# A change to a kernel

A Trainium2 kernel in Tile for eight cores. Each change is traced through the code before it is run; then its result is given, and at the end why.

## The inputs

From the reference program:

~~~python
D_MODEL = 1024
BATCH = 1
SEQ = 256
DEPTH = 2
CTX_LEN = 256
GRID_W = 64
EPS = 1e-6
A_HEADS = 4
A_QK = 128
A_V = 256
A_WIDTH = A_HEADS * A_V
A_CHUNK = 64
F_BIAS_LO = 3.0
F_BIAS_HI = 6.0
B_HEADS = 8
B_QK = 64
B_V = 128
B_WIDTH = B_HEADS * B_V
B_QBLOCK = 128
ROPE_AXIS_DIM = B_QK // 2
ROPE_THETA = 10000.0
C_GROUPS = 4
C_GROUP_DIM = 256
C_WIDTH = C_GROUPS * C_GROUP_DIM
N_BRANCH = 3
COL_SIZES = (
    A_HEADS * A_QK, A_HEADS * A_QK, A_WIDTH, 4 * A_HEADS, A_WIDTH, A_WIDTH,
    B_HEADS * 2 * B_QK, B_HEADS * 2 * B_QK, B_WIDTH, B_WIDTH,
    C_WIDTH, C_WIDTH,
    N_BRANCH * D_MODEL,
)
D_IN = 2 * A_HEADS * A_QK + 3 * A_WIDTH + 4 * A_HEADS + 4 * B_HEADS * B_QK + 2 * B_WIDTH + 2 * C_WIDTH + N_BRANCH * D_MODEL
kernel_name = "hybrid_mlstm_diffattn_fourier_prefix_block"
_drawn_inputs = setup_float32
def setup_float32(seed: int = 0) -> dict:
    key = jax.random.key(0)
    ks = jax.random.split(key, 24)
    f32 = jnp.float32
    nrm = lambda k, shape, s: jax.random.normal(k, shape, f32) * s
    f_base = jnp.linspace(F_BIAS_LO, F_BIAS_HI, A_HEADS, dtype=f32)
    zeros_h = jnp.zeros((A_HEADS,), f32)
    b_if = jnp.concatenate([zeros_h, f_base, zeros_h, f_base])[None, :] + nrm(ks[8], (DEPTH, 4 * A_HEADS), 0.1)
    return {
        "x": nrm(ks[0], (BATCH, SEQ, D_MODEL), 1.0),
        "c": nrm(ks[1], (BATCH, D_MODEL), 1.0),
        "ctx": nrm(ks[2], (BATCH, CTX_LEN, D_MODEL), 1.0),
        "c_ctx": nrm(ks[3], (D_MODEL,), 1.0),
        "norm_w": 1.0 + nrm(ks[4], (DEPTH, D_MODEL), 0.02),
        "w_ada": nrm(ks[5], (DEPTH, D_MODEL, 3 * D_MODEL), 0.5 * D_MODEL ** -0.5),
        "b_ada": nrm(ks[6], (DEPTH, 3 * D_MODEL), 0.02),
        "w_in": nrm(ks[7], (DEPTH, D_MODEL, D_IN), D_MODEL ** -0.5),
        "b_if": b_if,
        "a_norm_w": 1.0 + nrm(ks[9], (DEPTH, A_WIDTH), 0.02),
        "q_norm_w": 1.0 + nrm(ks[10], (DEPTH, B_QK), 0.02),
        "k_norm_w": 1.0 + nrm(ks[11], (DEPTH, B_QK), 0.02),
        "lambda_q1": nrm(ks[12], (DEPTH, B_QK), 0.1),
        "lambda_k1": nrm(ks[13], (DEPTH, B_QK), 0.1),
        "lambda_q2": nrm(ks[14], (DEPTH, B_QK), 0.1),
        "lambda_k2": nrm(ks[15], (DEPTH, B_QK), 0.1),
        "subln_w": 1.0 + nrm(ks[16], (DEPTH, B_V), 0.02),
        "w_a_out": nrm(ks[17], (DEPTH, A_WIDTH, D_MODEL), A_WIDTH ** -0.5),
        "w_b_out": nrm(ks[18], (DEPTH, B_WIDTH, D_MODEL), B_WIDTH ** -0.5),
        "w_c_out": nrm(ks[19], (DEPTH, C_WIDTH, D_MODEL), C_WIDTH ** -0.5),
        "w_out": nrm(ks[20], (DEPTH, D_MODEL, D_MODEL), D_MODEL ** -0.5),
    }
def setup_float32(seed=0):
    import zlib
    import numpy as np
    out = dict(_drawn_inputs(seed))
    spreads = {}
    factors = {'norm_w': 8.0,
     'b_ada': 2.995,
     'a_norm_w': 8.0,
     'q_norm_w': 8.0,
     'k_norm_w': 8.0,
     'lambda_q1': 8.0,
     'lambda_k1': 6.671,
     'lambda_q2': 6.597,
     'lambda_k2': 8.0,
     'subln_w': 8.0}
    for name, (base, spread) in spreads.items():
        noise = np.random.default_rng([zlib.crc32(name.encode()), seed]).standard_normal(out[name].shape)
        drawn = base * np.exp(spread * noise) if base else spread * noise
        out[name] = jnp.asarray(drawn.astype(out[name].dtype))
    for name, factor in factors.items():
        out[name] = (out[name] * factor).astype(out[name].dtype)
    return out
def setup_inputs():
    return {k: jnp.asarray(v).astype(jnp.bfloat16) for k, v in setup_float32(0).items()}
~~~

## The kernel

This version passes the check below. Parts that the changes do not touch are left out, as marked.

~~~python
import math
import einops
import ml_dtypes
import numpy as np
import concourse.bass as bass
from concourse import mybir
F32 = mybir.dt.float32
F16 = mybir.dt.float16
BF = mybir.dt.bfloat16
I32 = mybir.dt.int32
ALU = mybir.AluOpType
ACT = mybir.ActivationFunctionType
AX = mybir.AxisListType
EPS = 1e-6
GROUPS = [list(range(8))]
O_AQ, O_AK, O_AV, O_AG, O_AO, O_AZ = 0, 512, 1024, 2048, 2064, 3088
O_BQ, O_BK, O_BV, O_BZ, O_CU, O_CZ, O_MG = 4112, 5136, 6160, 7184, 8208, 9232, 10256
def input_shard_spec():
    s = ("core_a", "core_b", "hbm")
    return {
        "w_a_out": (None, None, s),
        "w_b_out": (None, None, s),
        "w_c_out": (None, None, s),
        "w_out": (None, None, s),
        "a_norm_w": (None, s),
        "w_ada": (None, None, s),
        "b_ada": (None, s),
    }
def _consts():
# ... lines 30 to 44 left out
    C, S = np.cos(ang) / 16, np.sin(ang) / 16
# ... lines 46 to 55 left out
class _Tile:
    def __init__(self, pool, shape, dt, name, tag, bufs, dyn, psum):
        self.pool, self.shape, self.dt, self.name, self.tag, self.bufs = pool, shape, dt, name, tag, bufs
        self.dyn, self.psum = dyn, psum
        self.real, self.ops, self.acc = None, [], []
        n = int(np.prod(shape[1:]))
        self.sh = np.broadcast_to(np.arange(n).reshape([1] + list(shape[1:])), shape)
    def __getitem__(self, i):
        return _AP(self, [], self.sh, self.dt)[i]
class _AP:
    def __init__(self, root, chain, sh, dt):
        self.root, self.chain, self.sh, self.dt = root, chain, sh, dt
    def _n(self, op, sh, dt=None):
        return _AP(self.root, self.chain + [op], sh, dt or self.dt)
    def __getitem__(self, i):
        t = i if isinstance(i, tuple) else (i,)
        u = tuple(slice(0, x.size) if isinstance(x, bass.DynSlice) else x for x in t)
        return self._n(("__getitem__", (i,), {}), self.sh[u])
    def rearrange(self, pat, **kw):
        return self._n(("rearrange", (pat,), kw), einops.rearrange(self.sh, pat, **kw))
    def unsqueeze(self, a):
        return self._n(("unsqueeze", (a,), {}), np.expand_dims(self.sh, a))
    def to_broadcast(self, shape):
        return self._n(("to_broadcast", (shape,), {}), np.broadcast_to(self.sh, shape))
    def bitcast(self, dt):
        return self._n(("bitcast", (dt,), {}), self.sh, dt)
    def span(self):
        x = self.sh[:1]
        return int(x.min()), int(x.max())
    def free(self):
        return int(np.prod(self.sh.shape[1:]))
    def get(self):
        r = self.root
        if r.real is None:
# ... lines 90 to 94 left out
            r.real = r.pool.tile(r.shape, r.dt, **kw)
# ... lines 96 to 101 left out
class _Pool:
    def __init__(self, rec, pool, bufs=1, dyn=False, psum=False):
        self.rec, self.pool, self.bufs, self.dyn, self.psum = rec, pool, bufs, dyn, psum
    def tile(self, shape, dt, name, tag=None, bufs=None):
        t = _Tile(self.pool, list(shape), dt, name, tag or name, bufs, self.dyn, self.psum)
        self.rec.add_tile(t, bufs or self.bufs)
        return t
# ... lines 109 to 111 left out
    def __init__(self, rec, eng, nc_eng):
        self.rec, self.eng, self.e = rec, eng, nc_eng
    def __getattr__(self, meth):
        def f(*a, **kw):
            return self.rec.add(self.eng, self.e, meth, a, kw)
        return f
def _aps(a, kw):
    outs, ins = [], []
    for i, x in enumerate(a):
        if isinstance(x, _AP):
            (outs if i == 0 else ins).append(x)
    for k, x in kw.items():
        if isinstance(x, _AP):
            (outs if k in ("out", "accum_out") else ins).append(x)
    return outs, ins
class _Rec:
    SERVES = {"exp": ("exp", "both"), "tanh": ("exp",), "ln": ("ln", "both"), "pre": ("both",)}
    LAT = {"PE": 130, "ACT": 190, "DVE": 130, "POOL": 150, "SP": 0}
# ... lines 130 to 142 left out
    def add_tile(self, t, bufs):
        key = (id(t.pool), t.tag)
        t.key = key
        t.prev = None
        if t.dyn:
            self.caps[key] = bufs
            return
        l = self.tags.setdefault(key, [])
        if len(l) >= bufs:
            t.prev = l[-bufs]
        l.append(t)
# ... lines 154 to 210 left out
    def add(self, eng, e, meth, a, kw):
        after = kw.pop("after", ())
# ... lines 213 to 222 left out
        if meth == "dma_start":
# ... lines 224 to 227 left out
            if outs:
# ... lines 229 to 232 left out
                def run():
                    op.hold = e.dma_start(**{k: r(v) for k, v in kw.items()})
                    if prev is not None:
                        self.tc.add_manual_dep(op.hold.ins if hasattr(op.hold, "ins") else op.hold, (prev.hold.ins if hasattr(prev.hold, "ins") else prev.hold).name,
                                               mybir.DependencyInfo(mybir.DependencyClass.Sync, mybir.DependencyReason.DATA), reason="queue depth")
# ... lines 238 to 257 left out
        def run():
            d, s = dst.get(), src.get()
            with tc.collective(replica_groups=GROUPS, shared_outs=[d], sems=1, stream=stream) as c:
                (rv,) = c.sems
                c.remote_dma_broadcast_einops(d, s, remote_sem=rv, repeat=pat)
                c.wait_inc(rv, 16, acquire=[d])
        op.run = run
        self._link(op, [dst], [src])
    def gap(self, o, s):
        return 0 if (s.eng == o.eng and (o.eng == "PE" or (o.eng == "SP" and s is not o.dep))) else o.lat
    def schedule(self):
# ... lines 269 to 271 left out
        for o in ops:
            o.npred = len(o.preds)
            for q in o.preds:
                q.succs.append(o)
        wire = lambda o: (650 if o.kind == "ag" else 0) + o.nbytes / (350.0 if o.kind == "ag" or getattr(o, "wide", False) else 180.0)
        for o in reversed(ops):
            o.prio = max([s.prio + self.gap(o, s) + (0 if s.eng == o.eng == "SP" and s is not o.dep else wire(o)) for s in o.succs] + [wire(o)]) + o.cost
            o.prio = max(o.prio, o.bonus) + o.extra + (1250 if o.kind == "dma" else 0)
        engs = ("PE", "ACT", "DVE", "POOL", "SP")
        free = dict.fromkeys(engs, 0.0)
# ... lines 282 to 303 left out
        while len(done) < len(ops):
            while unsched[up] in done:
                up += 1
            top = unsched[up].prio
            best = None
            for e in engs:
# ... lines 310 to 313 left out
                for o in cs:
                    r = max(o.ready, free[e])
                    ok = True
                    for t in o.tiles:
                        if t.dyn and t not in open_:
                            s = slots[t.key]
                            if not s:
                                ok = False
                                break
                            r = max(r, min(s))
                            if t.psum and sum(x <= r for x in s) <= 2 and o.prio < top - 4000:
                                ok = False
                                break
                    if ok:
                        lst.append((r, o))
                if not lst:
                    continue
                t0 = min(r for r, _ in lst)
                r, o = max(((r, o) for r, o in lst if r <= t0 + 40), key=lambda z: z[1].prio - (1300 if (z[1].tab and tab not in self.SERVES[z[1].tab]) else 0))
                if best is None or r < best[0]:
                    best = (r, o)
# ... lines 335 to 339 left out
            for t in o.tiles:
                if t.dyn and t not in open_:
                    s = slots[t.key]
                    ok = [x for x in s if x <= r]
                    ok = max(ok) if ok else min(s)
                    if t.psum and e == "PE" and t.dt == F32 and t.shape[0] == 128 and int(np.prod(t.shape[1:])) >= 128:
                        ok, warm = min(s), t
                        since = max(ok, free[e])
                    s.remove(ok)
                    open_.add(t)
            c = o.cost
            if e == "PE":
                t = since if warm is not None else r
                w = min(256, int(np.prod(warm.shape[1:]))) if warm is not None else 0
                while t > 24000 and t + 250 < r:
                    n = int((t + 8600) / 3413.33)
                    while tick < n:
                        streak = streak + 1 if count >= 3060 else 0
                        count = 0.0
# ... lines 359 to 362 left out
                n = int((r + 8600) / 3413.33)
                while tick < n:
                    streak = streak + 1 if count >= 3060 else 0
                    count = 0.0
# ... lines 367 to 369 left out
                count += o.cols[0]
            if o.tab and tab not in self.SERVES[o.tab]:
                c += 1300
                tab = self.SERVES[o.tab][0]
            free[e] = r + c
            if e == "PE": self.pe.append((o, r, c))
            if o.nbytes:
                st = max(free[e] + (1250 if o.kind == "dma" else 0), dma_free)
                dma_free = st + wire(o)
                o.fin = dma_free
# ... lines 380 to 386 left out
            for t in o.tiles:
                left[t] -= 1
                tend[t] = max(tend.get(t, 0), o.fin + o.lat)
                if left[t] == 0 and t.dyn:
                    slots[t.key].append(tend[t])
            for s in o.succs:
                s.ready = max(s.ready, free[e] if (s.eng == e == "SP" and s is not o.dep) else o.fin + self.gap(o, s))
                s.npred -= 1
                if s.npred == 0:
                    cand[s.eng].append(s)
        self.span = max(o.fin for o in ops)
        import collections as _c
        mm = _c.OrderedDict()
        for r, o in [z for z in out if not isinstance(z[1], tuple)]:
# ... lines 401 to 404 left out
            else:
                mm[k][2] = max(mm[k][2], o.fin); mm[k][3] += o.cost
        for n, a, b, c in mm.values(): print("MODEL", n, a, b, c)
        print("MODELSPAN", self.span)
        for o, r, c in self.pe: print("MPE", r, c, self.outs_of[o].name)
        return [o for _, o in out]
    def pad(self, tile, n):
        o = tile[:]
        if len(tile.shape) == 3:
            o = o.rearrange("p a b -> p (a b)")
        lhsT, rhs = self.padding
        self.nc.tensor.matmul(o[:, 0:n].get(), lhsT=lhsT.get(), rhs=rhs[:, 0:n].get(), start=True, stop=True)
    def emit(self):
        order = self.schedule()
        E = mybir.EngineType
        with self.tc.manual_schedule(engines={E.PE, E.Activation, E.DVE, E.Pool, E.SP}):
            for o in order:
                if isinstance(o, tuple):
                    self.pad(*o)
                else:
                    o.run()
def kernel(tc, ins, outs):
    with tc.sbuf_pool(name="cst", bufs=1) as cp, tc.sbuf_pool(name="wts", bufs=1) as wp, \
            tc.sbuf_pool(name="wk", bufs=1) as kp, tc.sbuf_pool(name="rot", bufs=2) as rp, \
            tc.psum_pool(name="ps", bufs=8) as pp:
        K = _Kernel(tc, ins, outs, cp, wp, kp, rp, pp)
        K.run()
        K.rec.padding = (K.id16b[:], K.neg[:])
        with tc.nc.allow_non_contiguous_dma(reason="small columns"):
            K.rec.emit()
class _Kernel:
    def __init__(self, tc, ins, outs, cp, wp, kp, rp, pp):
        self.tc, self.nc, self.ins, self.outs = tc, tc.nc, ins, outs
        nc = self.nc
        self.rec = R = _Rec(tc)
        self.cp, self.wp, self.kp = _Pool(R, cp), _Pool(R, wp), _Pool(R, kp)
        self.rp, self.pp = _Pool(R, rp, 2, True), _Pool(R, pp, 8, True, True)
        self.V, self.A, self.G = _Eng(R, "DVE", nc.vector), _Eng(R, "ACT", nc.scalar), _Eng(R, "POOL", nc.gpsimd)
        self.T, self.SY = _Eng(R, "PE", nc.tensor), _Eng(R, "SP", nc.sync)
        self.pid = nc.partition_id()
        self.head = self.pid // 2
        self.par = self.pid % 2
    def ps(self, shape, dt=F32):
        return self.pp.tile(shape, dt, name="ps", tag="ps")
    def stt(self, out, in0, sc, in1, op0, op1, **kw):
        return self.V.scalar_tensor_tensor(out, in0, sc, in1, op0, op1, **kw)
    def f1k(self):
        return self.rp.tile([128, 256], F32, name="f1k", tag="f1k", bufs=6)
    def rsqrt(self, dst, v, n, nm):
        V, stt = self.V, self.stt
        if n <= 2:
            self.G.tensor_tensor(dst, v, self.mh[:, 0:n], ALU.pow)
            return
        t = self.rp.tile([128, 16], I32, name="nwt_i")
        y = self.rp.tile([128, 16], F32, name="nwt_y")
        a = self.rp.tile([128, 16], F32, name="nwt_a")
        V.tensor_scalar(t[:, :n], v.bitcast(I32), 1, None, ALU.logical_shift_right)
        V.tensor_scalar(y[:, :n].bitcast(I32), t[:, :n], -1.0, 1597463007.0, ALU.mult, ALU.add)
        for it in range(2):
            o = dst if it == 1 else y[:, :n]
            stt(a[:, :n], y[:, :n], -0.5, y[:, :n], ALU.mult, ALU.mult)
            V.tensor_tensor(a[:, :n], a[:, :n], v, ALU.mult)
            stt(o, a[:, :n], 1.5, y[:, :n], ALU.add, ALU.mult)
    def allgather(self, dst, src, stream, pat="R p f -> S p R f", extra=0):
        self.rec.extra = extra
        self.rec.add_ag(dst, src, stream, pat)
        self.rec.extra = 0
    def load_late(self, l, part):
        src = self.ins["w_in"][l].rearrange("(k p) c -> p k c", p=128)
        for nm, off in (("cz", O_CZ), ("bz", O_BZ), ("az", O_AZ), ("ao", O_AO), ("mg2", O_MG + 2048), ("mg1", O_MG + 1024), ("mg0", O_MG))[4 * part:4 + 3 * part]:
            t = self.wp.tile([128, 8, 128], BF, name=f"w_{nm}{l}")
            self.SY.dma_start(out=t[:], in_=src[:, :, bass.ds(self.pid * 128 + off, 128)])
            self.W[l][nm] = t
    def load_w(self, l, mid=None):
        nc, SY, wp, ins, pid, head = self.nc, self.SY, self.wp, self.ins, self.pid, self.head
        src = ins["w_in"][l].rearrange("(k p) c -> p k c", p=128)
        W = {}
        def one(nm, offs):
            t = wp.tile([128, 8, 128 * len(offs)], BF, name=f"w_{nm}{l}", tag=f"w_{nm}{l}")
            for i, off in enumerate(offs):
                SY.dma_start(out=t[:, :, i * 128:(i + 1) * 128], in_=src[:, :, bass.ds(off, 128)])
            W[nm] = t
        qk = wp.tile([128, 8, 260], BF, name=f"w_qk{l}")
        g = wp.tile([128, 8, 16], BF, name=f"w_g16{l}")
# ... lines 489 to 503 left out
        t = wp.tile([128, 8, 256], BF, name=f"w_cu{l}")
# ... lines 505 to 507 left out
    def load_consts(self):
        nc, SY, cp, kp, ins, pid, par, dr = self.nc, self.SY, self.cp, self.kp, self.ins, self.pid, self.par, self.dr
        anw = cp.tile([128, 2], BF, name="anw")
        sub = cp.tile([128, 2], BF, name="sub")
        f32 = cp.tile([128, 642], F32, name="c_f32")
        SY.dma_start(out=f32[:], in_=dr["f32"][:, :])
        self.tri = f32[:, 0:384]
        self.rope = f32[:, 384:640].rearrange("p (a i x) -> p a i x", a=2, i=2)
        prm = {}
        for key, n in (("q_norm_w", 64), ("k_norm_w", 64), ("lambda_q1", 64), ("lambda_k1", 64), ("lambda_q2", 64), ("lambda_k2", 64), ("b_if", 16)):
            t = cp.tile([128, 2, n], BF, name="b_" + key)
            SY.dma_start(out=t[:], in_=ins[key].rearrange("(o l) c -> o l c", o=1).to_broadcast([128, 2, n]))
            prm[key] = t
        self.rm = f32[0:8, 640:642]
        sel = cp.tile([72, 1024], F16, name="c_sel")
        SY.dma_start(out=sel[:], in_=dr["sel"][:, :])
        self.sel = sel
        self.r3 = cp.tile([72, 128], BF, name="r3")
        self.G.memset(self.r3[:], 0.0)
        self.neg = cp.tile([128, 256], BF, name="neg16")
        SY.dma_start(out=self.neg[:], in_=dr["neg"][:, :])
        f16 = cp.tile([128, 1152], F16, name="c_f16")
# ... lines 530 to 532 left out
        self.ch = cp.tile([128, 4, 128], F16, name="c_ch")
# ... lines 534 to 538 left out
        self.xo = kp.tile([128, 4, 128], BF, name="xo", tag="D12")
        SY.dma_start(out=self.xo[:, 0:2, :], in_=ins["ctx"][0].rearrange("(t p) d -> p t d", p=128)[:, :, bass.ds(pid * 128, 128)])
        SY.dma_start(out=self.xo[:, 2:4, :], in_=ins["x"][0].rearrange("(t p) d -> p t d", p=128)[:, :, bass.ds(pid * 128, 128)])
    def gate_on(self, nm, ap):
        t = self.cp.tile([128, 2], ap.dt, name="on_" + nm)
        self.SY.dma_start(out=t[:], in_=ap)
    def load_wo(self, l):
        t = self.wp.tile([128, 4, 8, 128], BF, name=f"wo{l}")
        for i, nm in enumerate(("w_c_out", "w_b_out", "w_a_out", "w_out")):
            self.SY.dma_start(out=t[:, i, :, :], in_=self.ins[nm][l].rearrange("(k p) c -> p k c", p=128))
        self.WO[l] = t
    def load_ada(self, l):
        w = self.wp.tile([128, 8, 384], BF, name=f"wada{l}", tag="wada")
        src = self.ins["w_ada"][l].rearrange("(p k) c -> p k c", k=8)
        for h in range(2):
            self.SY.dma_start(out=w[:, 4 * h:4 * h + 4, :], in_=src[:, 4 * h:4 * h + 4, :])
        self.wada[l] = w
    def loads(self):
        nc, SY, cp, kp, ins, pid, par = self.nc, self.SY, self.cp, self.kp, self.ins, self.pid, self.par
# ... lines 558 to 561 left out
        self.mh = cp.tile([128, 2], F32, name="mh")
        self.G.memset(self.mh[:], -0.5)
        self.cc2 = cp.tile([128, 2, 8], BF, name="cc2")
        SY.dma_start(out=self.cc2[:, 0, :], in_=ins["c"][0].rearrange("(p k) -> p k", k=8))
        SY.dma_start(out=self.cc2[:, 1, :], in_=ins["c_ctx"][:].rearrange("(p k) -> p k", k=8))
        self.bada = cp.tile([128, 2, 3], BF, name="bada")
        nw16 = cp.tile([16, 128], BF, name="nw16")
        SY.dma_start(out=nw16[:], in_=ins["norm_w"].rearrange("l (k p) -> (l k) p", p=128))
        self.nw16 = nw16
        id32 = cp.tile([128, 128], F32, name="id32")
        SY.dma_start(out=id32[:], in_=dr["id32"][:, :])
        self.id32 = id32
        self.xt = []
        for nm, i in (("ctx", 0), ("x", 1)):
            t = kp.tile([128, 2, 1024], BF, name=f"xt{i}", tag=f"yaA{i}")
# ... lines 577 to 587 left out
    def cond_pre(self):
        V, A, cp = self.V, self.A, self.cp
        cf = cp.tile([128, 2, 8], F32, name="cf")
        V.tensor_copy(cf[:], self.cc2[:])
        th = cp.tile([128, 2, 8], F32, name="cth")
        A.activation(th[:], cf[:], ACT.Tanh, scale=0.5)
        self.tanh_end = th[:]
        self.stt(th[:], th[:], 1.0, cf[:], ALU.add, ALU.mult)
        V.tensor_scalar(th[:], th[:], 0.5, None, ALU.mult)
        sc4 = cp.tile([128, 8, 4], F16, name="sc4")
        V.tensor_copy(sc4[:, :, 0:2], th[:].rearrange("p j k -> p k j"))
        V.tensor_tensor(sc4[:, :, 2:4], th[:].rearrange("p j k -> p k j"), sc4[:, :, 0:2], ALU.subtract)
        self.sc4 = sc4
        self.badaf = cp.tile([128, 2, 3], F32, name="badaf")
        V.tensor_copy(self.badaf[:], self.bada[:])
        self.nwf = cp.tile([128, 2, 8], F32, name="nwf")
        nwc = cp.tile([16, 128], F32, name="nwc")
        V.tensor_copy(nwc[:], self.nw16[:])
        pn = self.ps([128, 16])
        self.T.transpose(pn[:], nwc[:], self.id32[0:16, 0:16])
        V.tensor_copy(self.nwf[:].rearrange("p l k -> p (l k)"), pn[:])
        self.AB, self.GT, self.own = [None] * 2, [None] * 2, [None] * 2
    def cond(self, l):
        V, cp, T = self.V, self.cp, self.T
# ... lines 612 to 615 left out
        mt = cp.tile([128, 3, 2], F32, name="mt")
        own = cp.tile([128, 3, 2], F32, name=f"own{l}")
# ... lines 618 to 620 left out
        g = cp.tile([128, 8, 3, 2], F32, name=f"ada{l}")
# ... lines 622 to 625 left out
        ab = cp.tile([128, 8, 4], F32, name=f"ab{l}")
# ... lines 627 to 630 left out
        gt = cp.tile([128, 2], F32, name=f"gt{l}")
        V.tensor_scalar(gt[:], flat[:, bass.ds(self.pid * 2 + 32, 2)], 0.5, None, ALU.mult)
        self.GT[l] = gt
    def small_params(self, l):
        V, A, G, cp, rp, P_, stt = self.V, self.A, self.G, self.cp, self.rp, self.prm, self.stt
        li = 0.8 - 0.6 * math.exp(-0.3 * l)
        pr = cp.tile([128, 2, 64], F32, name="lampr")
        G.tensor_tensor(pr[:, 0, :], P_["lambda_q1"][:, l, :], P_["lambda_k1"][:, l, :], ALU.mult)
        G.tensor_tensor(pr[:, 1, :], P_["lambda_q2"][:, l, :], P_["lambda_k2"][:, l, :], ALU.mult)
        sm = cp.tile([128, 2], F32, name="lamsm")
        V.tensor_reduce(sm[:], pr[:], AX.X, ALU.add)
        ex = cp.tile([128, 2], F32, name="lamex")
        A.activation(ex[:], sm[:], ACT.Exp)
        lm = cp.tile([128, 4], F32, name=f"lam{l}")
        lam = cp.tile([128, 2], F32, name="lamv")
# ... lines 646 to 651 left out
        P = {"lm": lm}
        wq = cp.tile([128, 2, 2, 64], F32, name="wqk")
# ... lines 654 to 657 left out
        ws = cp.tile([128, 4, 64], F32, name="wqs")
# ... lines 659 to 661 left out
        cw = cp.tile([128, 2, 4, 64], F32, name="cw")
        sw = cp.tile([128, 2, 4, 64], F32, name="sw")
# ... lines 664 to 667 left out
        aw = cp.tile([128, 2], F32, name=f"aw{l}")
# ... lines 669 to 671 left out
        bif = cp.tile([128, 4], F32, name=f"bif{l}")
# ... lines 673 to 675 left out
    def h0_stats(self):
        V, A, kp, rp = self.V, self.A, self.kp, self.rp
        self.dhl = []
        for H in range(2):
            ssq = kp.tile([128, 2], F32, name=f"ssq{H}")
            scr2 = kp.tile([128, 2, 1024], BF, name=f"scr{H}", tag=f"ycA{H}")
# ... lines 682 to 688 left out
            rstd = kp.tile([128, 2], F32, name=f"rstd{H}")
            self.rsqrt(rstd[:], ssq[:], 2, "x")
            d = kp.tile([128, 2, 2, 128], BF, name=f"dhl{H}", tag=f"D1{H}")
            for j in range(2):
                d32 = rp.tile([128, 128], F32, name="d32")
# ... lines 694 to 697 left out
    def h0(self):
        V, A, G, T, kp = self.V, self.A, self.G, self.T, self.kp
        self.hhi = [[None] * 8, [None] * 8]
        self.hlo = [[None] * 8, [None] * 8]
        AB = self.AB[0]
        for H in range(2):
            q = 1 - H
            lo8 = kp.tile([128, 8, 256], F16, name=f"hlo{H}", tag=f"ybA{H}")
            for k in range(8):
# ... lines 707 to 710 left out
                hi = kp.tile([128, 256], F16, name=f"hhi{H}{k}")
# ... lines 712 to 717 left out
    def residual0(self):
        id16b = self.cp.tile([128, 128], BF, name="id16b")
        self.id16b = id16b
        self.V.tensor_copy(id16b[:], self.id32[:])
    def xres0(self):
        self.xres = []
        for H in range(2):
            p = self.ps([128, 256], BF)
            for j in range(2):
                self.T.transpose(p[:, j * 128:(j + 1) * 128], self.xo[:, H * 2 + j, :], self.id16b[:])
            t = self.kp.tile([128, 256], F32, name=f"xres{H}")
            self.A.copy(t[:], p[:])
            self.xres.append(t)
    def h1(self, H):
        V, A, T, kp, rp = self.V, self.A, self.T, self.kp, self.rp
        xall, ssqa = self.xall[H], self.ssqa[H]
        sq1 = kp.tile([128, 2], F32, name=f"ssq{H}")
        V.tensor_reduce(sq1[:], ssqa[:].rearrange("p r f -> p f r"), AX.X, ALU.add)
        V.tensor_scalar(sq1[:], sq1[:], 1.0 / 1024, EPS, ALU.mult, ALU.add)
        rstd = kp.tile([128, 2], F32, name=f"rstd{H}")
        self.rsqrt(rstd[:], sq1[:], 2, "x")
        rb = self.ps([128, 256])
        for j in range(2):
            d32 = rp.tile([128, 128], F32, name="d32")
# ... lines 742 to 744 left out
        rbs = kp.tile([128, 256], F32, name=f"rbs{H}", tag=f"y2{H}")
        A.copy(rbs[:], rb[:])
        for k in range(8):
            u = self.f1k()
            (self.G if k in (3, 5, 7) else V).tensor_tensor(u[:], xall[:, k, :], rbs[:], ALU.mult)
            hi = kp.tile([128, 256], F16, name=f"hhi{H}{k}")
# ... lines 751 to 754 left out
            self.hhi[H][k] = hi
    def proj_tok(self, p, i, w, lo=False):
        H, c = i // 2, slice((i % 2) * 128, (i % 2) * 128 + 128)
        for k in range(8):
            self.T.matmul(p, lhsT=self.hhi[H][k][:, c], rhs=w(k), start=k == 0, stop=(k == 7 and not lo))
        if lo:
            for k in range(8):
                self.T.matmul(p, lhsT=self.hlo[H][k][:, c], rhs=w(k), start=False, stop=k == 7)
    def proj_T(self, l, name, H, lo=False):
        p = self.ps([128, 256])
        w = self.W[l][name]
        for k in range(8):
            self.T.matmul(p[:], lhsT=w[:, k, :], rhs=self.hhi[H][k][:], start=k == 0, stop=(k == 7 and not lo))
        if lo:
            for k in range(8):
                self.T.matmul(p[:], lhsT=w[:, k, :], rhs=self.hlo[H][k][:], start=False, stop=k == 7)
        return p
    def qk_gates(self, l, H):
        V, A, G, T, kp, rp = self.V, self.A, self.G, self.T, self.kp, self.rp
        W, P = self.W[l], self.P[l]
        first = l == 0
        L = self.L
        if H == 0:
            L["gat"] = kp.tile([128, 2, 8], F32, name="gat")
# ... lines 779 to 784 left out
        sqb = kp.tile([128, 2, 4], F32, name=f"sqb{H}")
# ... lines 786 to 788 left out
        for j in range(2):
# ... lines 790 to 802 left out
            t = kp.tile([128, 256], F32, name=f"qk32{i}")
# ... lines 804 to 810 left out
        rsb = kp.tile([128, 2, 4], F32, name=f"rsb{H}")
        self.rsqrt(rsb[:].rearrange("p j g -> p (j g)"), sb, 8, "b")
        dtq = F32 if first else F16
        idq = self.id32 if first else self.id16
        pT = self.ps([128, 2, 256], dtq)
        for j in range(2):
            r1 = self.f1k()
            o = kp.tile([128, 256], dtq, name=f"qkn{j}")
# ... lines 819 to 827 left out
            V.tensor_tensor(o[:, c].rearrange("p (g x) -> p g x", x=64), r1[:, c].rearrange("p (g x) -> p g x", x=64),
                            rsb[:, j, g0:4].unsqueeze(2).to_broadcast([128, ng, 64]), ALU.mult)
            for a in range(g0 // 2, 2):
                T.transpose(pT[:, a, j * 128:(j + 1) * 128], o[:, a * 128:(a + 1) * 128], idq[:])
        a0 = g0 // 2
        hi = kp.tile([128, 2, 256], F16, name=f"qkh{H}")
        A.copy(hi[:, a0:2, :], pT[:, a0:2, :])
        L["qkh"][H] = hi
        if first:
            lo = kp.tile([128, 2, 256], F16, name=f"qkl{H}")
            V.tensor_tensor(lo[:], pT[:], hi[:], ALU.subtract)
            L["qkl"][H] = lo
    def akq(self, l, H):
        V, A, kp = self.V, self.A, self.kp
        first, L = l == 0, self.L
        for nm, sc in (("ak", 1.0), ("aq", 128 ** -0.5)):
            if H == 0 and nm == "aq" and not first:
                continue
            p = self.proj_T(l, nm, H, lo=first)
            hi = kp.tile([128, 256], F16, name=f"{nm}h{H}")
            A.activation(hi[:], p[:], ACT.Copy, scale=sc)
            L[f"{nm}h{H}"] = hi
            if first:
                lo = kp.tile([128, 256], F16, name=f"{nm}l{H}")
                self.stt(lo[:], p[:], sc, hi[:], ALU.mult, ALU.subtract)
                L[f"{nm}l{H}"] = lo
    def vals(self, l, H):
        p = self.ps([128, 2, 256])
        for j in range(2):
            self.proj_tok(p[:, j, :], H * 2 + j, lambda k: self.W[l]["v"][:, k, :])
        t = self.kp.tile([128, 2, 2, 129], F16, name=f"vt{H}")
        self.A.copy(t[:, :, :, 0:128], p[:].rearrange("p j (a x) -> p j a x", a=2))
        self.G.memset(t[:, :, 0, 128:129], 1.0)
        self.L[f"vt{H}"] = t
    def gates(self, l):
        V, A, G, T, kp, stt = self.V, self.A, self.G, self.T, self.kp, self.stt
        tri, id32, rm = self.tri, self.id32, self.rm
        L = self.L
        ig, fg = L["gat"][:, 0, :], L["gat"][:, 1, :]
        A.preload_act_table_set("natural_log_exp_and_others", after=[self.tanh_end])
        na = kp.tile([128, 8], F32, name="g_na")
        stt(na[:], fg, -1.0, fg, ALU.mult, ALU.min)
        ex = kp.tile([128, 8], F32, name="g_ex")
        A.activation(ex[:], na[:], ACT.Exp)
        A.activation(ex[:], ex[:], ACT.Ln, bias=1.0)
        lf = kp.tile([128, 2, 4], F32, name="g_lf")
        stt(lf[:].rearrange("p d j -> p (d j)"), fg, 0.0, ex[:], ALU.min, ALU.subtract)
        pre = kp.tile([128, 2, 4], F32, name="g_pre")
        G.memset(pre[:, :, 0:1], 0.0)
        V.tensor_copy(pre[:, :, 1:2], lf[:, :, 0:1])
        V.tensor_tensor(pre[:, :, 2:3], lf[:, :, 0:1], lf[:, :, 1:2], ALU.add)
        V.tensor_tensor(pre[:, :, 3:4], pre[:, :, 2:3], lf[:, :, 2:3], ALU.add)
        pb = self.ps([128, 8])
        for d in range(2):
            T.matmul(pb[:, d * 4:d * 4 + 4], lhsT=tri[:, d * 128:(d + 1) * 128], rhs=lf[:, d, :], start=True, stop=False)
            T.matmul(pb[:, d * 4:d * 4 + 4], lhsT=tri[:, 256:384], rhs=pre[:, d, :], start=False, stop=True)
        bc = kp.tile([128, 2, 8], F32, name="g_bc")
        V.tensor_tensor(bc[:, 0, :], ig, pb[:], ALU.subtract)
        V.tensor_copy(bc[:, 1, :], pb[:])
        pt = self.ps([8, 256])
        T.transpose(pt[:, 0:128], bc[:, 0, :], id32[:])
        T.transpose(pt[:, 128:256], bc[:, 1, :], id32[:])
        cr = kp.tile([8, 256], F32, name="g_cr")
        V.tensor_copy(cr[:], pt[:])
        m1 = kp.tile([8, 128], F32, name="g_m1")
        m2 = kp.tile([8, 128], F32, name="g_m2")
        V.tensor_tensor_scan(m1[:], cr[:, 0:128], cr[:, 0:128], -3.0e38, ALU.max, ALU.max)
        V.tensor_tensor_scan(m2[:, ::-1], cr[:, 0:128][:, ::-1], cr[:, 0:128][:, ::-1], -3.0e38, ALU.max, ALU.max)
        pm = self.ps([8, 16])
        T.transpose(pm[0:1, 0:8], m1[:, 127:128], id32[0:8, 0:8])
        px = kp.tile([1, 2, 4], F32, name="g_px")
        tm = pm[0:1, 0:8].rearrange("p (d j) -> p d j", d=2)
        G.memset(px[:, :, 0:1], -3.0e38)
        V.tensor_copy(px[:, :, 1:2], tm[:, :, 0:1])
        V.tensor_tensor(px[:, :, 2:3], px[:, :, 1:2], tm[:, :, 1:2], ALU.max)
        V.tensor_tensor(px[:, :, 3:4], px[:, :, 2:3], tm[:, :, 2:3], ALU.max)
        pm2 = self.ps([8, 1])
        T.matmul(pm2[:], lhsT=px[:].rearrange("p d j -> p (d j)"), rhs=id32[0:1, 0:1], start=True, stop=True)
        V.tensor_scalar(m1[:], m1[:], rm[:, 0:1], None, ALU.mult)
        stt(m1[:], m2[:], rm[:, 1:2], m1[:], ALU.mult, ALU.add)
        V.tensor_scalar(m1[:], m1[:], pm2[:], -1.0, ALU.max, ALU.mult)
        rr = kp.tile([8, 128], F32, name="g_r")
        V.tensor_tensor(rr[:], m1[:], cr[:, 128:256], ALU.min)
        q1 = kp.tile([8, 128], BF, name="g_q1")
        q2 = kp.tile([8, 128], BF, name="g_q2")
        e1 = kp.tile([8, 128], F32, name="g_e1")
        r3 = self.r3
        V.tensor_copy(q1[:], rr[:])
        V.tensor_tensor(e1[:], rr[:], q1[:], ALU.subtract)
        A.copy(r3[0:8, :], q1[:])
        V.tensor_copy(q2[:], e1[:])
        A.copy(r3[32:40, :], q2[:])
        V.tensor_tensor(r3[64:72, :], e1[:], q2[:], ALU.subtract)
        pr = self.ps([128, 8])
        T.transpose(pr[:], rr[:], id32[0:8, 0:8])
        flo = kp.tile([128, 8], F32, name="g_fl")
        V.tensor_tensor(flo[:], pr[:], bc[:, 1, :], ALU.subtract)
        A.activation(flo[:], flo[:], ACT.Exp)
        L["flo"], L["ct"] = flo, bc[:, 0, :]
    def decay(self, l, H):
        A, T, kp, L = self.A, self.T, self.kp, self.L
# ... lines 929 to 931 left out
        for d in range(2):
            for j in range(2):
                x = d * 4 + H * 2 + (j ^ d)
                s = slice(j * 128, (j + 1) * 128)
                T.matmul(dg[:, d, s], lhsT=sel[:, x * 128:(x + 1) * 128], rhs=self.r3[:], start=True, stop=False)
                T.matmul(dg[:, d, s], lhsT=self.id16b[:], rhs=self.neg[:, d * 128:(d + 1) * 128], start=False, stop=True)
        for d in range(2):
            for j in range(2):
                if H == 0 and j == d:
                    continue
                x = d * 4 + H * 2 + (j ^ d)
                s = slice(j * 128, (j + 1) * 128)
                T.matmul(rb[:, d, s], lhsT=sel[:, x * 128:(x + 1) * 128], rhs=self.r3[:], start=True, stop=True)
        D = {}
        for js in range(2 * H + 2):
            t = kp.tile([128, 2, 256], F16, name=f"D{H}{js}")
# ... lines 948 to 960 left out
    def mlstm(self, l, H):
        V, A, G, T, kp, rp, L, stt = self.V, self.A, self.G, self.T, self.kp, self.rp, self.L, self.stt
        first = l == 0
        D = L[f"D{H}"]
        for js in range(2 * H + 2):
            hs, s = js // 2, slice((js % 2) * 128, (js % 2) * 128 + 128)
            p = self.ps([128, 256])
            T.matmul(p[:], lhsT=L[f"akh{hs}"][:, s], rhs=L[f"aqh{H}"][:], start=True, stop=not first)
            if first:
                T.matmul(p[:], lhsT=L[f"akh{hs}"][:, s], rhs=L[f"aql{H}"][:], start=False, stop=False)
                T.matmul(p[:], lhsT=L[f"akl{hs}"][:, s], rhs=L[f"aqh{H}"][:], start=False, stop=True)
            t = D[js]
            if hs < H:
                V.tensor_tensor(t[:], t[:], p[:].unsqueeze(1).to_broadcast([128, 2, 256]), ALU.mult)
            else:
                j = js % 2
                V.tensor_tensor(t[:, j, :], t[:, j, :], p[:], ALU.mult)
                V.tensor_tensor(t[:, 1 - j, s], t[:, 1 - j, s], p[:, s], ALU.mult)
        ssa = kp.tile([128, 2], F32, name=f"ssa{H}")
        hs_ = []
        for j in range(2):
# ... lines 982 to 988 left out
            rd = rp.tile([128, 2], F32, name="rden")
# ... lines 990 to 992 left out
            h = kp.tile([128, 128], F32, name=f"ha{H}{j}")
            A.activation(h[:], p[:, 0, 0:128], ACT.Copy, scale=rd[:, 0:1])
            stt(h[:], p[:, 1, 0:128], rd[:, 1:2], h[:], ALU.mult, ALU.add)
            scr = rp.tile([128, 128], F32, name="scr3")
            A.activation(scr[:], h[:], ACT.Square, accum_out=ssa[:, j:j + 1])
            hs_.append(h)
        sga = kp.tile([128, 8, 2], F32, name=f"sga{H}")
        self.allgather(sga[:], ssa[:], "ss")
        L[f"ha{H}"], L[f"sga{H}"] = hs_, sga
    def a_out(self, l, H):
        V, A, T, kp, rp, L, stt = self.V, self.A, self.T, self.kp, self.rp, self.L, self.stt
# ... lines 1004 to 1009 left out
        ssa = kp.tile([128, 2], F32, name=f"ssp{H}")
        V.tensor_reduce(ssa[:], sga[:, bass.ds(self.head * 2, 2), :].rearrange("p r f -> p f r"), AX.X, ALU.add)
        V.tensor_scalar(ssa[:], ssa[:], 1.0 / 256, EPS, ALU.mult, ALU.add)
        rsa = kp.tile([128, 2], F32, name=f"rsa{H}")
        self.rsqrt(rsa[:], ssa[:], 2, "a")
        pT = self.ps([128, 256], F16)
        for j in range(2):
            on = rp.tile([128, 128], F16, name="on")
            V.tensor_scalar(on[:], L[f"ha{H}"][j][:], rsa[:, j:j + 1], None, ALU.mult)
            T.transpose(pT[:, j * 128:(j + 1) * 128], on[:], self.id16)
        y = kp.tile([128, 256], F16, name=f"yaT{H}")
        stt(y[:], pT[:], self.P[l]["aw"][:, 0:1], sza[:], ALU.mult, ALU.mult)
        L[f"ya{H}"] = self.gather(y, f"yaA{H}", "sa")
    def silu2(self, l, name, H):
        p = self.proj_T(l, name, H)
        th = self.f1k()
        self.A.activation(th[:], p[:], ACT.Tanh, scale=0.5)
        o = self.kp.tile([128, 256], F16, name=f"s_{name}{H}")
        self.stt(o[:], th[:], 1.0, p[:], ALU.add, ALU.mult)
        return o
    def gather(self, y, tag, stream, extra=0):
        big = self.kp.tile([128, 8, 256], F16, name=tag, tag=tag)
        self.allgather(big[:], y[:], stream, extra=extra)
        return big
    def attn_tile(self, l, H, j, o):
        V, A, T, kp, rp, L = self.V, self.A, self.T, self.kp, self.rp, self.L
# ... lines 1036 to 1038 left out
        sm = rp.tile([128, 2], F32, name="sm")
        es = []
        for m in range(2):
# ... lines 1042 to 1050 left out
            mx = rp.tile([128, 1], F32, name="mx", bufs=4)
            V.tensor_reduce(mx[:], p[:, 0:n], AX.X, ALU.max, negate=True)
            e = kp.tile([128, n], F16, name=f"P{H}{j}{m}")
            A.activation(e[:], p[:, 0:n], ACT.Exp, bias=mx[:], accum_out=sm[:, m:m + 1])
            es.append(e)
        cf = rp.tile([128, 2], F32, name="cf")
        V.reciprocal(cf[:], sm[:])
        V.tensor_tensor(cf[:], cf[:], lm[:, 0:2], ALU.mult)
        dg = rp.tile([128, 2, 128], F16, name="dgB")
# ... lines 1060 to 1065 left out
        wts = rp.tile([128, 512], F16, name="wts")
# ... lines 1067 to 1069 left out
    def attn(self, l, H):
        V, A, T, kp, rp, L, P = self.V, self.A, self.T, self.kp, self.rp, self.L, self.P[l]
        ssb = kp.tile([128, 2], F32, name=f"ssb{H}")
        os_ = []
        for j in range(2):
            o = self.ps([128, 128])
            self.attn_tile(l, H, j, o[:])
            ob = kp.tile([128, 128], F32, name=f"ob{H}{j}")
            V.tensor_copy(ob[:], o[:])
            scr = rp.tile([128, 128], F32, name="scr3")
# ... lines 1080 to 1083 left out
        rso = kp.tile([128, 2], F32, name=f"rso{H}")
        self.rsqrt(rso[:], ssb[:], 2, "o")
        pT = self.ps([128, 256], F16)
        for j in range(2):
            on = rp.tile([128, 128], F16, name="on")
            V.tensor_scalar(on[:], os_[j][:], rso[:, j:j + 1], None, ALU.mult)
            T.transpose(pT[:, j * 128:(j + 1) * 128], on[:], self.id16)
        y = kp.tile([128, 256], F16, name=f"ybT{H}")
        self.stt(y[:], pT[:], P["aw"][:, 1:2], szb[:], ALU.mult, ALU.mult)
        L[f"yb{H}"] = self.gather(y, f"ybA{H}", "sb", 2500 if H else 0)
    def fourier(self, l, H):
        V, A, T, kp, rp, L = self.V, self.A, self.T, self.kp, self.rp, self.L
# ... lines 1096 to 1098 left out
        cut = kp.tile([128, 2, 256], F16, name=f"cut{H}")
        A.copy(cut[:], p[:])
        zs = []
        for d in range(2):
# ... lines 1103 to 1105 left out
            z = kp.tile([128, 512], F16, name=f"czz{d}")
# ... lines 1107 to 1113 left out
        y = kp.tile([128, 256], F16, name=f"ycT{H}")
        self.stt(y[:], sz[:], 0.5, yc[:], ALU.mult, ALU.mult)
        L[f"yc{H}"] = self.gather(y, f"ycA{H}", "sc", 5000 if H else 0)
    def merge(self, l, H):
        V, A, T, kp, rp, L, stt = self.V, self.A, self.T, self.kp, self.rp, self.L, self.stt
        thm = {}
        for i in (2, 1, 0):
            p = self.proj_T(l, f"mg{i}", H)
            t = kp.tile([128, 256], F16, name=f"thm{H}{i}")
# ... lines 1123 to 1125 left out
        y2 = kp.tile([128, 256], F32, name=f"y2{H}")
        y2h = kp.tile([128, 256], F16, name=f"y2h{H}")
# ... lines 1128 to 1139 left out
        if l == 1:
# ... lines 1141 to 1144 left out
            f = kp.tile([128, 2, 128], F32, name="xf", tag="D01")
            ob = kp.tile([128, 2, 128], BF, name="obf", tag="P010")
            V.tensor_tensor(f[:], p[:], self.gate_row[:].unsqueeze(1).to_broadcast([128, 2, 128]), ALU.mult)
            V.tensor_tensor(ob[:], f[:], self.xtok[:], ALU.add)
            oa = kp.tile([128, 2, 8, 128], BF, name="oall", tag="ybA1")
# ... lines 1150 to 1156 left out
        xn = kp.tile([128, 256], F32, name=f"xnew{l}{H}")
        stt(xn[:], p[:], gt[:, q:q + 1], self.xres[H][:], ALU.mult, ALU.add)
        if True:
# ... lines 1160 to 1164 left out
            so = kp.tile([128, 2], F32, name=f"sso{H}")
            self.so1 = so
            V.tensor_copy(so[:], pq[:])
            sa = kp.tile([128, 8, 2], F32, name=f"ssqa{H}")
            self.allgather(sa[:], so[:], "sq", extra=3000)
            xh = kp.tile([128, 256], F16, name=f"xh{H}")
# ... lines 1171 to 1174 left out
    def final_prep(self):
        pf = self.ps([128, 2, 128])
        for j in range(2):
            self.T.transpose(pf[:, j, :], self.xres[1][:, j * 128:(j + 1) * 128], self.id32[:])
        self.xtok = self.kp.tile([128, 2, 128], F32, name="xtok", tag="D00")
        self.A.copy(self.xtok[:], pf[:])
        dg = self.kp.tile([128, 128], F32, name="gdiag", tag="P001")
        self.V.tensor_scalar(dg[:], self.id32[:], self.GT[1][:, 0:1], None, ALU.mult)
        pg = self.ps([128, 128])
        self.T.matmul(pg[:], lhsT=self.tri[:, 256:384], rhs=dg[:], start=True, stop=True)
        self.gate_row = self.kp.tile([128, 128], F32, name="gate_row", tag="P000")
        self.A.copy(self.gate_row[:], pg[:])
# ... lines 1187 to 1247 left out
~~~

## The check

Each version is built for the chip and then run in the instruction-level simulator with its race detector on. The run must end, and the outputs must be finite and agree with the reference within bounds. A version can fail by a data race, a semaphore race, a deadlock, NaN or inf, wrong values, a read of memory that it has not written, or a refusal by the build. The simulator fills memory that was never written with NaN and refuses most reads of bytes that still belong to an earlier tile. Tile gives a tile its slot at its first write; tiles of one tag take their slots in the order in which the code first writes them, while other ready work may be reordered; a deadlock over slots is found when the kernel is built. The race detector takes semaphore waits and drains, with what follows from them, as order. Queue order serves between TensorE's matmuls and transposes, except in the row-tile case below; on another engine it does not order a compute instruction's write after an earlier compute instruction's read, whatever the distance. It also counts as data races, when nothing orders them, two engines on one PSUM bank and 32-partition quadrant, reads included; two matmuls from different row tiles of one tiling mode into one bank and quadrant; and two Pool instructions in which different Q7 cores both read or both write the same 16 partitions, the cores being counted from each operand's start partition. A wait on an engine's compute instruction covers its earlier compute instructions. Most reads of SBUF or PSUM bytes last written under another tensor's name are refused, padding included.

## Change 1, to the kernel above

~~~diff
--- before.py
+++ after.py
@@ -351,7 +351,7 @@
             if e == "PE":
                 t = since if warm is not None else r
                 w = min(256, int(np.prod(warm.shape[1:]))) if warm is not None else 0
-                while t > 24000 and t + 250 < r:
+                while t > 24000 and t + 700 < r:
                     n = int((t + 8600) / 3413.33)
                     while tick < n:
                         streak = streak + 1 if count >= 3060 else 0
@@ -522,6 +522,14 @@
         sel = cp.tile([72, 1024], F16, name="c_sel")
         SY.dma_start(out=sel[:], in_=dr["sel"][:, :])
         self.sel = sel
+        self.keep = cp.tile([128, 10], F32, name="keep")
+        self.cap = cp.tile([1, 8], F32, name="cap")
+        self.low = cp.tile([8, 1], F32, name="low")
+        self.G.memset(self.low[:], -3.0e38)
+        for t, x, y in ((self.keep, 1.0, 0.0), (self.cap, 3.0e38, -3.0e38)):
+            self.G.memset(t[:], x)
+            h = t.shape[1] // 2
+            self.G.memset(t[:, 0:h + 1:h], y)
         self.r3 = cp.tile([72, 128], BF, name="r3")
         self.G.memset(self.r3[:], 0.0)
         self.neg = cp.tile([128, 256], BF, name="neg16")
@@ -870,39 +878,32 @@
         ex = kp.tile([128, 8], F32, name="g_ex")
         A.activation(ex[:], na[:], ACT.Exp)
         A.activation(ex[:], ex[:], ACT.Ln, bias=1.0)
-        lf = kp.tile([128, 2, 4], F32, name="g_lf")
-        stt(lf[:].rearrange("p d j -> p (d j)"), fg, 0.0, ex[:], ALU.min, ALU.subtract)
-        pre = kp.tile([128, 2, 4], F32, name="g_pre")
-        G.memset(pre[:, :, 0:1], 0.0)
-        V.tensor_copy(pre[:, :, 1:2], lf[:, :, 0:1])
-        V.tensor_tensor(pre[:, :, 2:3], lf[:, :, 0:1], lf[:, :, 1:2], ALU.add)
-        V.tensor_tensor(pre[:, :, 3:4], pre[:, :, 2:3], lf[:, :, 2:3], ALU.add)
+        lf = kp.tile([128, 2, 5], F32, name="g_lf")
+        G.memset(lf[:, :, 0:1], 0.0)
+        stt(lf[:, :, 1:5], fg.rearrange("p (d j) -> p d j", d=2), 0.0, ex[:].rearrange("p (d j) -> p d j", d=2), ALU.min, ALU.subtract)
+        pre = kp.tile([128, 2, 5], F32, name="g_pre")
+        V.tensor_tensor_scan(pre[:].rearrange("p d j -> p (d j)"), self.keep[:], lf[:].rearrange("p d j -> p (d j)"), 0.0, ALU.mult, ALU.add)
         pb = self.ps([128, 8])
         for d in range(2):
-            T.matmul(pb[:, d * 4:d * 4 + 4], lhsT=tri[:, d * 128:(d + 1) * 128], rhs=lf[:, d, :], start=True, stop=False)
-            T.matmul(pb[:, d * 4:d * 4 + 4], lhsT=tri[:, 256:384], rhs=pre[:, d, :], start=False, stop=True)
+            T.matmul(pb[:, d * 4:d * 4 + 4], lhsT=tri[:, d * 128:(d + 1) * 128], rhs=lf[:, d, 1:5], start=True, stop=False)
+            T.matmul(pb[:, d * 4:d * 4 + 4], lhsT=tri[:, 256:384], rhs=pre[:, d, 0:4], start=False, stop=True)
         bc = kp.tile([128, 2, 8], F32, name="g_bc")
         V.tensor_tensor(bc[:, 0, :], ig, pb[:], ALU.subtract)
         V.tensor_copy(bc[:, 1, :], pb[:])
-        pt = self.ps([8, 256])
-        T.transpose(pt[:, 0:128], bc[:, 0, :], id32[:])
-        T.transpose(pt[:, 128:256], bc[:, 1, :], id32[:])
-        cr = kp.tile([8, 256], F32, name="g_cr")
-        V.tensor_copy(cr[:], pt[:])
+        cr = self.ps([8, 256])
+        T.transpose(cr[:, 0:128], bc[:, 0, :], id32[:])
+        T.transpose(cr[:, 128:256], bc[:, 1, :], id32[:])
         m1 = kp.tile([8, 128], F32, name="g_m1")
         m2 = kp.tile([8, 128], F32, name="g_m2")
-        V.tensor_tensor_scan(m1[:], cr[:, 0:128], cr[:, 0:128], -3.0e38, ALU.max, ALU.max)
-        V.tensor_tensor_scan(m2[:, ::-1], cr[:, 0:128][:, ::-1], cr[:, 0:128][:, ::-1], -3.0e38, ALU.max, ALU.max)
+        V.tensor_tensor_scan(m1[:], cr[:, 0:128], self.low[:].to_broadcast([8, 128]), -3.0e38, ALU.max, ALU.max)
+        V.tensor_tensor_scan(m2[:, ::-1], cr[:, 0:128][:, ::-1], self.low[:].to_broadcast([8, 128]), -3.0e38, ALU.max, ALU.max)
         pm = self.ps([8, 16])
         T.transpose(pm[0:1, 0:8], m1[:, 127:128], id32[0:8, 0:8])
-        px = kp.tile([1, 2, 4], F32, name="g_px")
-        tm = pm[0:1, 0:8].rearrange("p (d j) -> p d j", d=2)
-        G.memset(px[:, :, 0:1], -3.0e38)
-        V.tensor_copy(px[:, :, 1:2], tm[:, :, 0:1])
-        V.tensor_tensor(px[:, :, 2:3], px[:, :, 1:2], tm[:, :, 1:2], ALU.max)
-        V.tensor_tensor(px[:, :, 3:4], px[:, :, 2:3], tm[:, :, 2:3], ALU.max)
+        px = kp.tile([1, 8], F32, name="g_px")
+        G.memset(px[:, 0:1], -3.0e38)
+        V.tensor_tensor_scan(px[:, 1:8], pm[0:1, 0:7], self.cap[:, 1:8], -3.0e38, ALU.max, ALU.min)
         pm2 = self.ps([8, 1])
-        T.matmul(pm2[:], lhsT=px[:].rearrange("p d j -> p (d j)"), rhs=id32[0:1, 0:1], start=True, stop=True)
+        T.matmul(pm2[:], lhsT=px[:], rhs=id32[0:1, 0:1], start=True, stop=True)
         V.tensor_scalar(m1[:], m1[:], rm[:, 0:1], None, ALU.mult)
         stt(m1[:], m2[:], rm[:, 1:2], m1[:], ALU.mult, ALU.add)
         V.tensor_scalar(m1[:], m1[:], pm2[:], -1.0, ALU.max, ALU.mult)
~~~

### Trace

1. Hunks in order.
 - `schedule`: the pad threshold goes from `t + 250 < r` to `t + 700 < r`. It touches PE filler matmuls.
 - `load_consts`: new constants `keep` [128,10], `cap` [1,8] and `low` [8,1], all F32 in pool `cst`, filled by Pool memsets.
 - `gates`, forget part: `lf` and `pre` become [128,2,5]. One scan replaces a copy and two adds, and the matmul slices shift.
 - `gates`, transposes: the SBUF copy `g_cr` goes, and `cr` is now the PSUM tile itself (tag `ps`, [8,256] F32 = 1024 B, one bank). The second operand of the two scans becomes a broadcast of `low`.
 - `gates`, carry maximum: `px` becomes [1,8], with one scan against `cap`.

2. Pad threshold. Each pad writes a `warm` tile that is about to be opened, with `start=True, stop=True`. A higher threshold gives fewer pads. Could a tile depend on a pad for its written bytes? A pad is only issued when PE would idle, and the printed consumers read columns that real matmuls or transposes write. The users of `dg` and `rb` in `decay` are partly left out, so nothing is claimed there. No fault appears in the printed lines.

3. Constant fill, run by hand. For `keep`, `h = 10 // 2 = 5`, and the slice `0:6:5` names columns 0 and 5, so `keep` = 0,1,1,1,1,0,1,1,1,1. For `cap`, `h = 4`, and `0:5:4` names columns 0 and 4, so they hold -3.0e38 and the rest hold 3.0e38. Both magnitudes lie below fp32's 3.4e38. `t.shape` is the list kept in `_Tile`, so `t.shape[1]` exists.

4. Are the two overlapping Pool memsets a race? Both operands start at partition 0, so each Q7 core writes the same 16 partitions in both. The overlap is write-after-write on one tile, and Tile tracks that and supplies the semaphore. `cap` uses only partition 0 and `low` partitions 0 to 7, again from the same core. The writers of all three are recorded beside `self.r3`, which `gates` already needs from `load_consts`. Closed by `self.G.memset(t[:], x)`, which covers every byte before the DVE readers.

5. `lf`. The Pool memset writes columns 0 of both d; `stt(lf[:, :, 1:5], ...)` writes columns 1 to 4. Together they fill all 10. `fg` and `ex` are [128,8], split as (d j) with d=2, giving [128,2,4], which equals the output shape. The old code flattened `lf` in that same order. All operands are SBUF and start at partition 0.

6. Prefix scan. Each step is (keep × state) + lf with initial 0.0. With f0..f3 the entries of d=0:
 - i=0: 0·0+0 = 0.
 - i=1: f0. i=2: f0+f1. i=3: f0+f1+f2. i=4: the full sum, unused.
 - i=5: 0·state+0 = 0, the restart for d=1. i=6..9 repeat the pattern.
 The old `pre` held 0, f0, f0+f1, f0+f1+f2. `pre[:, d, 0:4]` gives exactly those, and `rhs=lf[:, d, 1:5]` gives the four original values. The state is finite, so 0·state makes no NaN. If the scan multiplied by the other operand instead, the result would differ. The call places `keep` first and `lf` second with `ALU.mult, ALU.add`, the usual in0-op0-state, then op1-in1 form. The Trainium skill does not give the formula. The old calls used the same operand and operator twice, so they do not fix it either; a small uncertainty remains.

7. Layer 1 reuse. `lf` and `pre` are single-buffered tags. Layer 1's first writes (Pool for `lf`, DVE for `pre`) take the slot after layer 0's matmuls and scan release it; Tile inserts that wait. The gates of layer 1 write every byte afresh, so no stale name is read.

8. `cr` in PSUM. Two transposes write columns 0:128 and 128:256. The `m1` scan reads only 0:128, so by bytes it depends on the first transpose alone. Can DVE read while PE still writes the other half of the same bank and quadrant? That would be a collision, which the Trainium skill's page on PSUM describes as error-raising even for disjoint columns. Tile's bank tracker serializes any same-bank pair of two engines within a tensor, so DVE and PE are ordered whichever is issued first. The removed `V.tensor_copy(cr[:], pt[:])` carried that wait for the whole bank; the tracker now supplies it per reader. The second transpose clears written-bits, not data, so the first half stays readable.

9. Operand legality of the new PSUM reads. The PSUM page allows a VectorE instruction at most one tensor input from PSUM.
 - `m1` and `m2` scans: `cr` in PSUM, `low` in SBUF. One.
 - `V.tensor_tensor(rr[:], m1[:], cr[:, 128:256], ALU.min)`: one.
 - `px` scan: `pm` in PSUM, `cap` in SBUF. One.
 The old scans passed `cr` twice, which would have been two; the change to `low` removes that. All starts are fp32-aligned: column 1 of `cap` is byte 4. All outputs go to SBUF.

10. Values of the `m1`/`m2` scans. max(max(cr, state), -3.0e38) is the running maximum, because every real value exceeds -3.0e38. `low` broadcasts [8,1] to [8,128]; `m2` reads it unreversed, which is the same constant. Right under either operand order.

11. `px` scan, 7 elements, against `cap[:, 1:8]` = big, big, big, -3.0e38, big, big, big. With p0..p7 in `pm`:
 - px1 = p0; px2 = max(p0,p1); px3 = max(p0..p2).
 - px4 = min(max(..,p3), -3.0e38) = -3.0e38, the restart.
 - px5 = p4; px6 = max(p4,p5); px7 = max(p4..p6).
 px0 is the Pool memset. The old tile held the same eight numbers in (d j) order. `lhsT=px[:]` is [1,8], and the product is [8,1], matching `pm2`.

12. PSUM slots. `cr` now stays open until `rr`, past `pm` and `pm2`. Eight slots exist; `pb` ends at `bc`, and `pm` ends at the `px` scan before `pm2` opens, so the chain holds `cr` plus one. Can this lock? `schedule` opens a tile only when `slots[t.key]` is non-empty, and a slot returns at `left[t] == 0`. In the emitted order every release therefore precedes the reuse, and the extra hold likely costs at most delay. The reserve test on priority is present in the loop and favours the chain's tiles when they are near `top`.

13. SBUF space. The constants add 40+32+4 B plus padding, `lf` and `pre` grow 8 B each, and `g_cr` frees 1024 B. The total falls.

14. Weighing. No certain fault was found. The riskiest new access is the `m1` scan reading the bank that PE's second transpose writes; Tile's same-bank ordering closes it. The remaining doubts are the scan's operand order, strided memset slices and the altered schedule. The forecast is that the version passes.

Verdict before the run: it passes the check (chance of passing: 87 in 100).

### Result

The version passed the check.

## Why change 1 passed

A near version was refused by the build:

~~~text
AssertionError: tensor_tensor_scan: data0 and data1 cannot both be in PSUM
~~~

From that version to this one:

~~~diff
--- before.py
+++ after.py
@@ -525,4 +525,6 @@
         self.keep = cp.tile([128, 10], F32, name="keep")
         self.cap = cp.tile([1, 8], F32, name="cap")
+        self.low = cp.tile([8, 1], F32, name="low")
+        self.G.memset(self.low[:], -3.0e38)
         for t, x, y in ((self.keep, 1.0, 0.0), (self.cap, 3.0e38, -3.0e38)):
             self.G.memset(t[:], x)
@@ -894,6 +896,6 @@
         m1 = kp.tile([8, 128], F32, name="g_m1")
         m2 = kp.tile([8, 128], F32, name="g_m2")
-        V.tensor_tensor_scan(m1[:], cr[:, 0:128], cr[:, 0:128], -3.0e38, ALU.max, ALU.max)
-        V.tensor_tensor_scan(m2[:, ::-1], cr[:, 0:128][:, ::-1], cr[:, 0:128][:, ::-1], -3.0e38, ALU.max, ALU.max)
+        V.tensor_tensor_scan(m1[:], cr[:, 0:128], self.low[:].to_broadcast([8, 128]), -3.0e38, ALU.max, ALU.max)
+        V.tensor_tensor_scan(m2[:, ::-1], cr[:, 0:128][:, ::-1], self.low[:].to_broadcast([8, 128]), -3.0e38, ALU.max, ALU.max)
         pm = self.ps([8, 16])
         T.transpose(pm[0:1, 0:8], m1[:, 127:128], id32[0:8, 0:8])
~~~

The likeliest place to break was the copy that went: `V.tensor_copy(cr[:], pt[:])` is removed, so `cr = self.ps([8, 256])` is itself a PSUM tile. The earlier scans passed `cr` as both data inputs. That was legal while `cr` was the SBUF tile `g_cr`; with `cr` in PSUM it gives one VectorE instruction two PSUM tensor inputs.

The near version kept those scans, and the build stopped with `tensor_tensor_scan: data0 and data1 cannot both be in PSUM`. The message states the rule. The Trainium skill's PSUM page gives the chip's side: of two PSUM tensor inputs the second reads as zeros, with no error. That outcome was not run here.

This version differs only in `low` and the two scans. `self.low[:].to_broadcast([8, 128])` puts the second input in SBUF, so only `cr` comes from PSUM. `self.G.memset(self.low[:], -3.0e38)` writes `low` before it is read. The result is unchanged: each step takes the maximum of `cr`, the running state and -3.0e38, so -3.0e38 alters nothing for values above it. `m2` reads `low` unreversed, which is harmless because it is constant per partition.

The other PSUM readers stay legal: `rr` pairs `m1` with `cr`, and the `px` scan pairs `pm` with `self.cap`, one PSUM input each.

The trace in hindsight. The forecast was right. Step 9 decided it: it counted PSUM inputs per instruction and said `low` removes the second, which is exactly what the near version's refusal shows. Step 14 named the bank shared with the second transpose as the riskiest access; the near run instead shows the input count, already closed in step 9. Step 6 left the scan's operand order open: the pass settles it in the simulator, since swapping `keep` and `lf` would change `pre`. The pass also shows that the strided memsets and the altered schedule hold there. Step 2 rested partly on left-out lines of `schedule` and `decay`. Nothing was run on a chip.

To carry over. When a change drops a copy to SBUF and lets VectorE read the PSUM tile directly, count the PSUM tensor inputs of every instruction that reads it, above all a scan that passes the same tile twice.
